# A change to a kernel

A Trainium2 kernel in raw Bass. Each change is traced through the code before it is run; then its result is given, and at the end why.

## The inputs

From the reference program:

~~~python
D_MODEL = 1024
BATCH = 1
SEQ = 512
DEPTH = 2
N_EVEN = (DEPTH + 1) // 2
N_ODD = DEPTH // 2
D_FF = 2816
POOL_WINDOWS = (2, 4, 8, 16)
POOL_GROUPS = len(POOL_WINDOWS)
POOL_DIM = D_MODEL // 2
POOL_GROUP_DIM = POOL_DIM // POOL_GROUPS
MLA_HEADS = 8
QK_NOPE_DIM = D_MODEL // 16
QK_ROPE_DIM = D_MODEL // 32
QK_HEAD_DIM = QK_NOPE_DIM + QK_ROPE_DIM
V_HEAD_DIM = D_MODEL // 16
Q_LORA_RANK = 3 * D_MODEL // 8
KV_LORA_RANK = D_MODEL // 4
ROPE_THETA = 10000.0
Q_BLOCK = 128
MIX_IN_EVEN = POOL_DIM + Q_LORA_RANK + KV_LORA_RANK + QK_ROPE_DIM
MIX_OUT_EVEN = POOL_DIM + MLA_HEADS * V_HEAD_DIM
CONV_DIM = D_MODEL
CONV_WIDTH = 3
NORM_EPS = 1e-6
DEPTH_2 = 1
MIX_WIDTH = D_MODEL
FNET_WIDTH = MIX_WIDTH // 2
FNET_GROUPS = 4
FNET_GROUP_DIM = FNET_WIDTH // FNET_GROUPS
HEAD_DIM = 64
N_Q_HEADS = (MIX_WIDTH - FNET_WIDTH) // HEAD_DIM
N_KV_HEADS = 2
GQA_GROUP = N_Q_HEADS // N_KV_HEADS
ATTN_WIDTH = N_Q_HEADS * HEAD_DIM
KV_WIDTH = N_KV_HEADS * HEAD_DIM
GRID_W = 64
def setup_inputs(seed=0):
    out = dict(first_inputs(seed))
    for name, value in second_inputs(seed + 1).items():
        if name != "x":
            out[name + "_2"] = value
    return out
def setup_inputs(seed=0):
    import zlib
    import numpy as np
    out = dict(_drawn_inputs(seed))
    spreads = {}
    factors = {'a_q_a_norm': 8.0,
     'a_kv_a_norm': 5.697,
     'a_q_head_norm': 8.0,
     'a_k_head_norm': 8.0,
     'ffn1_norm_2': 4.35,
     'mix_norm_2': 3.957,
     'fnet_b_2': 29.45,
     'q_norm_2': 8.0,
     'k_norm_2': 8.0,
     'ffn2_norm_2': 4.732}
    for name, (base, spread) in spreads.items():
        noise = np.random.default_rng([zlib.crc32(name.encode()), seed]).standard_normal(out[name].shape)
        drawn = base * np.exp(spread * noise) if base else spread * noise
        out[name] = __import__('jax').numpy.asarray(drawn.astype(out[name].dtype))
    for name, factor in factors.items():
        out[name] = (out[name] * factor).astype(out[name].dtype)
    return out
~~~

## The kernel

This version passes the check below. Parts that the changes do not touch are left out, as marked.

~~~python
import math
from contextlib import ExitStack
import numpy as np
import concourse.bass as bass
from concourse import mybir
from concourse.alu_op_type import AluOpType as ALU
F = mybir.dt.float32
R = mybir.dt.float32r
ACT = mybir.ActivationFunctionType
AX = mybir.AxisListType.X
T = 512
D = 1024
KT = D // 128
EPS = 1e-6
# ... lines 15 to 29 left out
class Queue:
    def __init__(self, sem):
        self.sem, self.count, self.items = sem, 0, []
    def __call__(self, fn, *waits, inc=True):
        self.items.append((fn, [w for w in flat(waits)], inc))
# ... lines 35 to 38 left out
    def play(self, eng):
        seen = {}
        for fn, waits, inc in self.items:
            for sem, value in waits:
# ... lines 43 to 48 left out
def flat(waits):
    for w in waits:
# ... lines 51 to 56 left out
class Ring:
# ... lines 58 to 61 left out
    def take(self):
        i = self.next % len(self.items)
        self.next += 1
        assert not self.held[i], "its last user is not yet named"
        self.held[i] = True
        waits, self.tokens[i] = self.tokens[i], []
        return i, self.items[i], waits
    def free(self, i, *tokens):
        self.held[i] = False
        self.tokens[i] += list(tokens)
def build(nc, a, out):
    with ExitStack() as ctx:
# ... lines 74 to 81 left out
        X = sb("X", [128, KT, T], F)
        Xh = sb("Xh", [128, KT, T], R)
        Xl = sb("Xl", [128, KT, T], R)
# ... lines 85 to 91 left out
        half = sb("half", [128, 32], F)
        rb = Ring([sb(f"rb{i}", [128, T], F) for i in range(2)])
# ... lines 94 to 97 left out
        r4s = Ring([sb(f"r4{i}", [128, 4], F) for i in range(4)])
        banks = Ring([ctx.enter_context(nc.psum_tensor(f"bank{i}", [128, 512], F)) for i in range(8)])
# ... lines 100 to 102 left out
        ident = col("ident", 0, 128)
        t_par = (s_par, 16)
        sp(lambda e: e.dma_start(par[:, :], a["par"]).then_inc(s_par, 16), inc=False)
        for t in range(KT):
            sp(lambda e, t=t: e.dma_start(X[:, t, :], a["xT"][t * 128:(t + 1) * 128, :]).then_inc(s_x, 16), inc=False)
        t_x = (s_x, 16 * KT)
        t_ones = pool(lambda e: e.memset(ones[:, :], 1.0))
        t_half = pool(lambda e: e.memset(half[:, :], -0.5))
        t_identR = act(lambda e: e.activation(identR[:, :], ident, ACT.Copy), t_par)
        t_maskR = act(lambda e: e.activation(maskR[:, :], col("mask", 0, 128), ACT.Copy), t_par)
        def chunks(w, k0, k1, n0, n1, per=None):
            n = n1 - n0
            per = per or min(4, CAP // n)
            got = []
            for k in range(k0, k1, per * 128):
                top = min(k1, k + per * 128)
                full = (top - k) // 128
                parts = []
                if full:
                    parts.append((128, 0, full, w[k:k + full * 128, n0:n1].rearrange("(k p) n -> p k n", p=128)))
                if rest := (top - k) % 128:
                    src = w[k + full * 128:top, n0:n1].rearrange("(k p) n -> p k n", k=1)
                    parts.append((rest, full, 1, src))
                got.append((parts, n, full + (rest > 0)))
            return got
        def chunks_ffn(wg, wu, wd):
            f, got = wg.shape[1], []
            for n0 in range(0, f, 256):
                n1 = min(f, n0 + 256)
                got += chunks(wg, 0, D, n0, n1, 4) + chunks(wu, 0, D, n0, n1, 4)
            for n0 in range(0, D, 256):
                got += chunks(wd, 0, f, n0, n0 + 256)
            return got
# ... lines 136 to 143 stand in the diff
            stream += chunks(a["a_w_q_up"][0], 0, 384, n0, n1)
        stream += chunks(a["a_w_pool"][0].rearrange("g c d -> (g c) d"), 0, 512, 0, 128)
        for n0 in range(0, D, 256):
            stream += chunks(a["a_w_out"][0], 0, D, n0, n0 + 256)
        for w in ("ffn2", "ffn1"):
            l = 0 if w == "ffn2" else 1
            stream += chunks_ffn(a[w + "_w_gate"][l], a[w + "_w_up"][l], a[w + "_w_down"][l])
        for m in range(KT):
            for part in (1, 2, 0):
                n0 = part * D + m * 128
                stream += chunks(a["c_w_in"][0], 0, D, n0, n0 + 128, 8)
        for n0 in range(0, D, 256):
            stream += chunks(a["c_w_out"][0], 0, D, n0, n0 + 256)
        stream += chunks_ffn(a["ffn2_w_gate"][1], a["ffn2_w_up"][1], a["ffn2_w_down"][1])
        stream += chunks_ffn(a["ffn1_w_gate_2"], a["ffn1_w_up_2"], a["ffn1_w_down_2"])
        for n0 in (1024, 512, 768, 0, 256):
            stream += chunks(a["w_in_2"], 0, D, n0, n0 + 256, 4)
        stream += chunks(a["dft_c"], 0, 128, 0, 256)
        stream += chunks(a["dft_cs"], 0, T, 0, T)
        stream += chunks(a["dft_ss"], 0, T, 0, T)
        stream += chunks(a["fnet_w_2"].rearrange("g c d -> (g c) d"), 0, 512, 0, 128)
        for n0 in range(0, D, 256):
# ... lines 166 to 172 left out
        def fetch():
# ... lines 174 to 179 left out
            waits, raw_used[r] = raw_used[r], []
            for rows, k0, nk, src in parts:
                dst = raw[r][0:rows, k0 * width:(k0 + nk) * width].rearrange("p (k n) -> p k n", n=width)
                sp(lambda e, dst=dst, src=src, r=r: e.dma_start(dst, src).then_inc(s_raw[r], 16), waits, inc=False)
                raw_fill[r] += 16
            landed[n] = (s_raw[r], raw_fill[r])
        def split():
# ... lines 187 to 194 left out
            for rows, k0, nk, _ in parts:
                sl = slice(k0 * width, (k0 + nk) * width)
                src, hi, lo = raw[r][0:rows, sl], wh[s][0:rows, sl], wl[s][0:rows, sl]
                th = act(lambda e, hi=hi, src=src: e.activation(hi, src, ACT.Copy), landed[n], freed)
                tl = dve(lambda e, hi=hi, lo=lo, src=src: e.tensor_tensor(lo, src, hi.bitcast(F), ALU.subtract),
                         th, landed[n], freed)
                tokens += [th, tl]
# ... lines 202 to 204 left out
        def use_chunk():
            n = pos["use"]
            pos["use"] += 1
            while pos["split"] <= min(n + AHEAD, len(stream) - 1):
                split()
            _, width, nk = stream[n]
            s = n % N_SPLIT
            h = wh[s][:, :].rearrange("p (k n) -> p k n", n=width) if CAP % width == 0 else \
                wh[s][:, 0:nk * width].rearrange("p (k n) -> p k n", n=width)
            l = wl[s][:, :].rearrange("p (k n) -> p k n", n=width) if CAP % width == 0 else \
                wl[s][:, 0:nk * width].rearrange("p (k n) -> p k n", n=width)
            return h, l, nk, ready.pop(n)
# ... lines 217 to 224 stand in the diff
        x_used = []
        def square_into(src, n, cell, *waits):
            p = src.shape[0]
            if n == 0:
                i, buf, w = acc.take()
                tok = act(lambda e: e.activation(buf[0:p, :], src, ACT.Square), *waits, w)
                return (i, buf, tok)
            i, buf, prev = cell
            j, s, w = sq.take()
            t1 = act(lambda e: e.activation(s[0:p, :], src, ACT.Square), *waits, w)
            t2 = dve(lambda e: e.tensor_tensor(buf[:, :], buf[:, :], s[:, :], ALU.add), t1, prev)
            sq.free(j, t2)
            return (i, buf, t2)
        def x_ready(t, tok, gain):
            xs["tok"][t] = tok
            if gain is not None:
                g = col(gain, t)
                th = act(lambda e: e.activation(Xh[:, t, :], X[:, t, :], ACT.Copy, scale=g), tok, x_used, t_par)
                tl = dve(lambda e: e.scalar_tensor_tensor(Xl[:, t, :], X[:, t, :], g, Xh[:, t, :].bitcast(F),
# ... lines 244 to 246 left out
        def token_stats(cells, n):
            b, bank, w = banks.take()
            got = []
            for c, (i, buf, tok) in enumerate(cells):
                for t in range(4):
                    tp = pe(lambda e, c=c, t=t, buf=buf: e.matmul(
                        bank[:, 4 * c + t:4 * c + t + 1], buf[:, t * 128:(t + 1) * 128], ones[:, 0:1],
                        start=True, stop=True), w, tok, t_ones)
                acc.free(i, tp)
            for c in range(len(cells)):
                k, v, wv = small.take()
                t1 = dve(lambda e, c=c, v=v: e.tensor_scalar(v[:, 0:4], bank[:, 4 * c:4 * c + 4], 1.0 / n[c], EPS,
                                                             ALU.mult, ALU.add), tp, wv)
                banks.free(b, t1)
                m, r4, wr = r4s.take()
                t2 = pool(lambda e, v=v, r4=r4: e.tensor_tensor(r4[:, :], v[:, 0:4], half[:, 0:4], ALU.pow),
                          t1, t_half, wr)
                small.free(k, t2)
                got.append((m, r4, t2))
            return got
        norm = {}
# ... lines 268 to 289 left out
        def proj(widths, kt, hook=None, hi=None, lo=None, dep=None, tail=128):
            hi, lo, dep = hi or Xh, lo or Xl, dep or (lambda k: x_split[k])
            held = [banks.take() for _ in widths]
            k, toks = 0, []
            first = True
            while k < kt:
                h, l, nk, tok = use_chunk()
                for kk in range(nk):
                    p = tail if k + kk == kt - 1 else 128
                    for m, wd in enumerate(widths):
                        b, bank, w = held[m]
                        sl = slice(m * 128, m * 128 + wd)
                        last = k + kk == kt - 1
                        tp = mm3(bank[0:wd, :], h[0:p, kk, sl], l[0:p, kk, sl], hi[0:p, k + kk, :], lo[0:p, k + kk, :],
                                 first, last, w, tok, dep(k + kk), inc=last or (kk == nk - 1 and m == len(widths) - 1))
                        if last:
                            toks.append(tp)
                    first = False
                chunk_done(tp)
                k += nk
                if hook:
                    hook()
            return [(b, bank, tp) for (b, bank, _), tp in zip(held, toks)], tp
# ... lines 313 to 320 left out
        def residual(hi, lo, kt, dep, factor, gain, tail=128):
# ... lines 322 to 339 left out
        def ffn(f, gain_next):
            nt = -(-f // 128)
            tail = f - (nt - 1) * 128
            with ExitStack() as scope:
                old = fence()
                Hh = sb(f"Hh{pos['use']}", [128, nt, T], R, scope)
                Hl = sb(f"Hl{pos['use']}", [128, nt, T], R, scope)
                tmp = Ring([sb(f"ft{pos['use']}_{i}", [128, T], F, scope) for i in range(3)], old)
                hdep = [None] * nt
                hook = hooks(None, stats_a, stats_b)
                for n0 in range(0, f, 256):
# ... lines 351 to 354 left out
                    for m, wd in enumerate(widths):
# ... lines 356 to 367 left out
                        t4 = dve(lambda e, A=A, B=B, wd=wd: e.tensor_tensor(A[0:wd, :], A[0:wd, :], B[0:wd, :],
                                                                           ALU.mult), t2, t3)
                        tmp.free(j, t4)
                        t5 = act(lambda e, A=A, ht=ht, wd=wd: e.activation(Hh[0:wd, ht, :], A[0:wd, :], ACT.Copy),
                                 t4, old)
                        t6 = dve(lambda e, A=A, ht=ht, wd=wd: e.tensor_tensor(
                            Hl[0:wd, ht, :], A[0:wd, :], Hh[0:wd, ht, :].bitcast(F), ALU.subtract), t5, t4, old)
                        tmp.free(i, t6)
                        hdep[ht] = [t5, t6]
                end_norm()
                x_used[:] = [last]
                residual(Hh, Hl, nt, lambda k: hdep[k], 0.5, gain_next, tail)
        def split_tile(hi, lo, src, scale, *waits, func=None):
            th = act(lambda e: e.activation(hi, src, ACT.Copy, scale=scale), *waits)
            tl = dve(lambda e: e.scalar_tensor_tensor(lo, src, scale, hi.bitcast(F), ALU.mult, ALU.subtract),
                     th, *waits)
            return [th, tl]
        def split_plain(hi, lo, src, *waits):
            th = act(lambda e: e.activation(hi, src, ACT.Copy), *waits)
            tl = dve(lambda e: e.tensor_tensor(lo, src, hi.bitcast(F), ALU.subtract), th, *waits)
# ... lines 388 to 400 stand in the diff
                q = slice(i * 128, i * 128 + 128)
                tp = mm3(bank[:, 0:n], QTh[:, q], QTl[:, q], KTh[:, 0:n], KTl[:, 0:n], True, not causal, w, deps,
                         inc=True)
                if causal:
                    tp = pe(lambda e: e.matmul(bank[:, n - 128:n], identR[:, :], maskR[:, :], start=False, stop=True),
                            t_identR, t_maskR)
                if i == 3:
# ... lines 408 to 423 stand in the diff
                for c in range(n // 128):
# ... lines 425 to 436 stand in the diff
                for j in range(4):
                    q0 = 128 * j if causal else 0
                    vh, vl, tv = V(j)
# ... lines 440 to 459 stand in the diff
                def s(name, shape, dt):
                    return sb("a_" + name, shape, dt, scope)
                RB = s("RB", [128, 10, T], R)
                QT = Ring([s(f"QT{i}", [128, 2, T], R) for i in range(2)], old)
                KTr = Ring([s(f"KT{i}", [128, 2, T], R) for i in range(2)], old)
                Vh = s("Vh", [128, 4, T], R)
                Vl = s("Vl", [128, 4, T], R)
                qtm = s("qtm", [128, 4, 8, 96], F)
                ktm = s("ktm", [128, 4, 8, 96], F)
                Pr = Ring([s(f"P{i}", [128, T], F) for i in range(3)], old)
                zf = Ring([s(f"zf{i}", [128, T], F) for i in range(2)], old)
                krT = s("krT", [32, T], F)
                up, T1, T2 = (s(n, [128, 528], F) for n in ("up", "T1", "T2"))
                krm = s("krm", [128, 4, 32], F)
                krr = s("krr", [128, 4, 32], F)
                krs = s("krs", [128, 4, 32], F)
                tabs = s("tabs", [128, 4, 4, 32], F)
                gcol = s("gcol", [128, 1], F)
# ... lines 478 to 484 left out
                for n, g in ((0, "gq"), (2, "gk")):
# ... lines 486 to 490 left out
                    t_tab.append(dve(lambda e, n=n, g2=g2: e.tensor_tensor(tabs[:, n + 1, :, 0:16], sin[:, :, 0:16], g2,
                                                                          ALU.mult), t_par, old))
                    t_tab.append(dve(lambda e, n=n, g1=g1: e.tensor_tensor(tabs[:, n + 1, :, 16:32], sin[:, :, 16:32],
                                                                          g1, ALU.mult), t_par, old))
                t_gc = dve(lambda e: e.tensor_tensor(gcol[:, :], col("kqcol", 0), col("kqcol", 1), ALU.mult), t_par, old)
                t_zero = [pool(lambda e, b=b: e.memset(b[:, 0:16], 0.0), old) for b in (up, T1, T2)]
                hook = hooks(None, stats_a, stats_b)
                lat = [None] * 5
                cells = [None, None]
                lath = [RB[:, i, :] for i in range(5)]
                latl = [RB[:, 5 + i, :] for i in range(5)]
                def latent(n, b, bank, tok):
                    _, r, tr = norm["rb"]
                    i, z, w = zf.take()
                    t1 = dve(lambda e: e.tensor_tensor(z[:, :], bank[:, :], r[:, :], ALU.mult), tok, tr, w)
                    banks.free(b, t1)
                    norm["uses"].append(t1)
                    g = col("qa", n) if n < 3 else col("kva", n - 3)
                    lat[n] = split_tile(lath[n], latl[n], z[:, :], g, t1, old, t_par)
# ... lines 510 to 525 stand in the diff
                    prev = pooled[g - 1][1] if g else t_zero
                    tu = dve(lambda e: e.tensor_tensor(up[:, 16:], bank[:, :], r[:, :], ALU.mult), tok, tr, prev, old)
                    banks.free(b, tu)
                    norm["uses"].append(tu)
                    src, dst, ts = up, T1, tu
                    for k in range(g + 1):
                        o = 1 << k
                        ts = dve(lambda e, src=src, dst=dst, o=o: e.tensor_tensor(
                            dst[:, 16:], src[:, 16:], src[:, 16 - o:528 - o], ALU.add), ts, prev, t_zero)
                        src, dst = dst, (T2 if dst is T1 else T1)
                    inv = col("inv", 16 * g, 16)
                    t1 = dve(lambda e: e.tensor_tensor(dst[:, 16:32], src[:, 16:32], inv, ALU.mult), ts, t_par)
                    t2 = dve(lambda e: e.tensor_tensor(dst[:, 16:32], dst[:, 16:32], up[:, 16:32], ALU.subtract), t1)
                    t3 = dve(lambda e: e.scalar_tensor_tensor(dst[:, 32:], src[:, 32:], 1.0 / (2 << g), up[:, 32:],
                                                              ALU.mult, ALU.subtract), ts)
                    ring = (QT, KTr)[g % 2]
                    i, buf, w = ring.take()
                    th = split_plain(buf[:, 0, :], buf[:, 1, :], dst[:, 16:], t2, t3, w)
                    pooled[g] = (ring, th, i, buf)
                def token_major(c, t, kt, k0, h, l, w, tok, n):
                    b, bank, wb = banks.take()
                    for k in range(kt):
                        sl = slice(t * 128, t * 128 + 128)
# ... lines 549 to 569 stand in the diff
                t_ssr = dve(lambda e: e.tensor_reduce(ssr[:, :], krs[:, :, :], AX, ALU.add), t2, old)
                def rotate(dst, src, tc, ts, shape, *waits):
                    i, A, wa = ra.take()
                    j, B, wb = rbb.take()
                    n = shape[1]
                    A, B = A[:, 0:n, :], B[:, 0:n, :]
                    u1 = dve(lambda e: e.tensor_tensor(A, src, tc, ALU.mult), *waits, wa)
                    u2 = dve(lambda e: e.tensor_tensor(B[:, :, 0:16], src[:, :, 16:32], ts[:, :, 0:16], ALU.mult),
                             *waits, wb)
                    u3 = dve(lambda e: e.tensor_tensor(B[:, :, 16:32], src[:, :, 0:16], ts[:, :, 16:32], ALU.mult),
                             *waits, wb)
                    u4 = dve(lambda e: e.tensor_tensor(dst, A, B, ALU.add), u1, u2, u3, *waits)
# ... lines 582 to 584 left out
                t_krr = rotate(krr[:, :, :], krm[:, :, :], tabs[:, 2], tabs[:, 3], [128, 4, 32], t1, t_tab, old)[1]
                vdep, kdep = [[] for _ in range(4)], [[] for _ in range(4)]
                for c in range(2):
                    h, l, _, tok = use_chunk()
                    hs = slice(4 * c, 4 * c + 4)
                    for t in range(4):
# ... lines 591 to 599 left out
                        u3 = dve(lambda e, t=t, s4=s4, hs=hs: e.tensor_reduce(ssk[:, t, hs], s4, AX, ALU.add), u2, old)
                        sq.free(i, u3)
                        vs = slice(256 * c, 256 * c + 256)
                        hi = Vh[:, t, vs].rearrange("p (h c) -> p h c", h=4)
                        lo = Vl[:, t, vs].rearrange("p (h c) -> p h c", h=4)
                        tv = split_tile(hi, lo, v4[:, :, 64:128], r1, tp, tk, old)
                        banks.free(b, u1, u2, *tv)
                        vdep[t] += tv
                        kdep[t] += [u1, u3]
                    chunk_done(tp)
                    w1 = dve(lambda e, hs=hs: e.tensor_tensor(vk[:, :, hs], ssk[:, :, hs],
                                                              bc(ssr[:, :], 2, [128, 4, 4]), ALU.add),
                             *kdep, t_ssr, old)
                    w2 = dve(lambda e, hs=hs: e.tensor_scalar(vk[:, :, hs], vk[:, :, hs], 1.0 / 96, EPS, ALU.mult,
                                                              ALU.add), w1)
                    w3 = pool(lambda e, hs=hs: e.tensor_tensor(rk[:, :, hs], vk[:, :, hs], half[:, 0:16].rearrange(
                        "p (a b) -> p a b", a=4), ALU.pow), w2, t_half, old)
                    kdep[c] = list(kdep[c]) + [w3]
                    if c == 0:
# ... lines 619 to 624 stand in the diff
                    hs = slice(h0, h0 + nh)
                    for t in range(4):
                        b, bank, tp = token_major(0, t, 3, 0, h, l, None, tok, nh * 96)
                        q4 = bank[:, 0:nh * 96].rearrange("p (h c) -> p h c", c=96)
                        u1 = act(lambda e, t=t, q4=q4, hs=hs: e.activation(qtm[:, t, hs, 0:64], q4[:, :, 0:64],
                                                                          ACT.Copy), tp, old)
                        i, sb_, w = sq.take()
                        s4 = sb_[:, 0:nh * 96].rearrange("p (h c) -> p h c", c=96)
                        u2 = act(lambda e, q4=q4, s4=s4: e.activation(s4, q4, ACT.Square), tp, w)
                        u3 = dve(lambda e, t=t, s4=s4, hs=hs: e.tensor_reduce(ssq[:, t, hs], s4, AX, ALU.add), u2, old)
                        sq.free(i, u3)
                        shape = [128, nh, 32]
                        tc, ts = bc(tabs[:, 0, t, :], 1, shape), bc(tabs[:, 1, t, :], 1, shape)
                        u4 = rotate(qtm[:, t, hs, 64:96], q4[:, :, 64:96], tc, ts, shape, u2, t_tab, old)
# ... lines 639 to 663 stand in the diff
                    ring, ths, i, buf = pooled[g]
                    b, bank, w = banks.take()
                    tp = mm3(bank[:, :], h[:, g, :], l[:, g, :], buf[:, 0, :], buf[:, 1, :], True, True, w, tok, ths,
                             inc=True)
                    ring.free(i, tp)
# ... lines 669 to 702 stand in the diff
            toks, last = [], None
            for mp in range(4):
                got, last = proj([128, 128], KT, dep=dep)
                for m, (b, bank, tok) in enumerate(got):
                    t = 2 * mp + m
                    tx = dve(lambda e, bank=bank, t=t: e.tensor_tensor(X[:, t, :], bank[:, :], X[:, t, :], ALU.add),
                             tok, xs["tok"][t], xs["busy"][t])
                    banks.free(b, tx)
                    toks.append(tx)
                    xs["acc"] = square_into(X[:, t, :], t, xs["acc"], tx)
                    xs["tok"][t] = tx
            x_used[:] = [last]
            for t in range(KT):
                g = col(gain_next, t)
                x_split[t] = split_tile(Xh[:, t, :], Xl[:, t, :], X[:, t, :], g, toks[t], x_used, t_par)
# ... lines 718 to 764 left out
        def mixer_fnet_gqa(gain_next):
            with ExitStack() as scope:
# ... lines 767 to 769 left out
                RB = s("RB", [128, 8, T], R)
# ... lines 771 to 795 left out
                def rotate(dst, src, tc, ts, n, *waits):
                    i, A, wa = ra.take()
                    j, B, wb = rbb.take()
                    A = A[:, 0:n * 64].rearrange("p (h c) -> p h c", c=64)
                    B = B[:, 0:n * 64].rearrange("p (h c) -> p h c", c=64)
                    u1 = dve(lambda e: e.tensor_tensor(A, src, tc, ALU.mult), *waits, wa)
                    us = []
                    for o in (0, 16, 32, 48):
                        p = o ^ 16
                        us.append(dve(lambda e, o=o, p=p: e.tensor_tensor(
                            B[:, :, o:o + 16], src[:, :, p:p + 16], ts[:, :, o:o + 16], ALU.mult), *waits, wb))
                    u4 = dve(lambda e: e.tensor_tensor(dst, A, B, ALU.add), u1, *us, *waits)
# ... lines 808 to 812 left out
                for blk in range(3):
# ... lines 814 to 866 left out
                    if blk == 0:
                        w1 = dve(lambda e: e.tensor_scalar(vk[:, :, :], ssk[:, :, :], 1.0 / 64, EPS, ALU.mult, ALU.add),
                                 *kdep, old)
                        w2 = pool(lambda e: e.tensor_tensor(rk[:, :, :], vk[:, :, :], half[:, 0:8].rearrange(
# ... lines 871 to 960 left out
                for g in range(4):
                    b, bank, w = banks.take()
                    tp = mm3(bank[:, :], h[:, g, :], l[:, g, :], RB[:, g, :], RB[:, 4 + g, :], True, True, w, tok,
                             mdep[g], inc=True)
                    bias = col("fb", g)
                    th = act(lambda e, g=g, bank=bank, bias=bias: e.activation(Xh[:, g, :], bank[:, :], ACT.Identity,
                                                                              bias=bias), tp, x_used, t_par)
                    tl = dve(lambda e, g=g, bank=bank, bias=bias: e.scalar_tensor_tensor(
                        Xl[:, g, :], bank[:, :], bias, Xh[:, g, :].bitcast(F), ALU.add, ALU.subtract),
                        th, tp, x_used, t_par)
                    ccdep[g] = [th, tl]
                    banks.free(b, th, tl)
                chunk_done(tp)
                def head(h):
                    def make():
                        p, off, kv = h // 2, 64 * (h % 2), h // 4
                        rows = slice(off, off + 64)
                        def V(j):
                            return (V2h[:, j, kv].rearrange("p a b -> p (a b)"),
                                    V2l[:, j, kv].rearrange("p a b -> p (a b)"), vdep[j])
                        return (QTs[rows, 0, p, :], QTs[rows, 1, p, :], KTs[rows, 0, kv, :], KTs[rows, 1, kv, :], V,
# ... lines 982 to 988 stand in the diff
            fetch()
        for t in range(KT):
            x_ready_late(t, t_x, "ffn1_0")
        ffn(2816, "mix_0")
        mixer_pool_mla("ffn2_0")
        ffn(2816, "ffn1_1")
        ffn(2816, "mix_1")
        mixer_conv("ffn2_1")
        ffn(2816, "ffn1_2")
        ffn(2752, "mix_2")
# ... lines 999 to 1002 left out
        _, r, tr = norm["rb"]
        with ExitStack() as scope:
            old = fence()
            fin = [sb(f"fin{t}", [128, T], F, scope) for t in range(KT)]
            for t in range(KT):
                tf = dve(lambda e, t=t: e.scalar_tensor_tensor(fin[t][:, :], X[:, t, :], col("final", t), r[:, :],
# ... lines 1009 to 1014 left out
        def _(e):
            sp.play(e)
            e.wait_ge(s_out, 16 * KT)
# ... lines 1018 to 1041 left out
    cc, sc = angles((pos % 64).astype(f), 32)
# ... lines 1043 to 1097 left out
~~~

## The check

Each version is built for the chip and then run in the instruction-level simulator with its race detector on. The run must end, and the outputs must be finite and agree with the reference within bounds. A version can fail by a data race, a semaphore race, a deadlock, NaN or inf, wrong values, a read of memory that it has not written, or a refusal by the build. The simulator fills memory that was never written with NaN and refuses most reads of bytes that still belong to an earlier tile.

## Change 1, to the kernel above

~~~diff
--- before.py
+++ after.py
@@ -136,8 +136,8 @@
         stream = []
         stream += chunks_ffn(a["ffn1_w_gate"][0], a["ffn1_w_up"][0], a["ffn1_w_down"][0])
         wi = a["a_w_in"][0]
-        for n0, n1 in ((512, 768), (768, 1024), (1024, 1184), (0, 256), (256, 512)):
-            stream += chunks(wi, 0, D, n0, n1, 4)
+        for n0, n1 in ((0, 256), (256, 512), (896, 1024), (1024, 1184), (512, 768), (768, 896)):
+            stream += chunks(wi, 0, D, n0, n1, 8 if n1 - n0 == 128 else 4)
         for n0 in (0, 512):
             stream += chunks(a["a_w_kv_up"][0], 0, 256, n0, n0 + 512)
         for n0, n1 in ((0, 288), (288, 576), (576, 768)):
@@ -217,8 +217,8 @@
         def chunk_done(token):
             split_used[(pos["use"] - 1) % N_SPLIT].append(token)
         def mm3(o, lh, ll, rh, rl, start, stop, *waits, inc=False, skip=False):
-            pe(lambda e: e.matmul(o, lh, rl, start=start, stop=False, skip_group_check=skip), *waits, inc=False)
-            pe(lambda e: e.matmul(o, ll, rh, start=False, stop=False, skip_group_check=skip), inc=False)
+            pe(lambda e: e.matmul(o, ll, rh, start=start, stop=False, skip_group_check=skip), *waits, inc=False)
+            pe(lambda e: e.matmul(o, lh, rl, start=False, stop=False, skip_group_check=skip), inc=False)
             return pe(lambda e: e.matmul(o, lh, rh, start=False, stop=stop, skip_group_check=skip), inc=inc)
         xs = {"tok": [None] * KT, "acc": None, "gain": None}
         x_split = [None] * KT
@@ -388,13 +388,13 @@
             return [th, tl]
         def bc(ap, axis, shape):
             return ap.unsqueeze(axis).to_broadcast(shape)
-        def attention(heads, causal, PT, Pr, mx, sc, t_sc, nb, L, Li, cc, ccdep, old):
+        def attention(heads, causal, PT, Pr, mx, sc, nb, L, Li, cc, ccdep, old, prep=None):
             PTh, PTl = PT
             pt_free = [list(old) for _ in range(4)]
             state = {}
             def scores(h, i):
                 if i == 0:
-                    state[h] = {"ops": heads[h](), "p": []}
+                    state[h] = {"ops": heads[h](), "p": [], "pt": []}
                 QTh, QTl, KTh, KTl, V, off, deps, done = state[h]["ops"]
                 n = 128 * (i + 1) if causal else T
                 b, bank, w = banks.take()
@@ -408,16 +408,20 @@
                     done(tp)
                 c = 4 * h + i
                 t1 = dve(lambda e: e.tensor_reduce(mx[:, c:c + 1], bank[:, 0:n], AX, ALU.max), tp, old)
-                s1 = sc(i, h)
+                s1, ts = sc(i, h)
                 t2 = dve(lambda e: e.scalar_tensor_tensor(nb[:, c:c + 1], mx[:, c:c + 1], -1.0, s1, ALU.mult,
-                                                          ALU.mult), t1, t_sc, old)
+                                                          ALU.mult), t1, ts, old)
                 j, P, wp = Pr.take()
                 t3 = act(lambda e: e.activation(P[:, 0:n], bank[:, 0:n], ACT.Exp, bias=nb[:, c:c + 1], scale=s1,
-                                                accum_out=L[:, c:c + 1]), t2, t_sc, wp, old)
+                                                accum_out=L[:, c:c + 1]), t2, ts, wp, old)
                 banks.free(b, t3)
+                state[h]["p"].append([j, P, n, t3])
+            def normalise(h, i):
+                p = state[h]["p"][i]
+                _, P, n, t3 = p
+                c = 4 * h + i
                 t4 = dve(lambda e: e.reciprocal(Li[:, c:c + 1], L[:, c:c + 1]), t3, old)
-                t5 = dve(lambda e: e.tensor_scalar(P[:, 0:n], P[:, 0:n], Li[:, c:c + 1], None, ALU.mult), t4, t3)
-                state[h]["p"].append((j, P, n, t5))
+                p[3] = dve(lambda e: e.tensor_scalar(P[:, 0:n], P[:, 0:n], Li[:, c:c + 1], None, ALU.mult), t4, t3)
             def turn(h, i):
                 j, P, n, tok = state[h]["p"][i]
                 b, bank, w = banks.take()
@@ -425,12 +429,18 @@
                     tp = pe(lambda e, c=c: e.transpose(bank[:, c * 128:(c + 1) * 128], P[:, c * 128:(c + 1) * 128],
                                                        ident), w, tok, t_par)
                 Pr.free(j, tp)
+                return b, bank, n, tp
+            def turned_high(h, i, b, bank, n, tp):
+                dh = PTh[:, 0:n // 128, i * 128:(i + 1) * 128]
+                src = bank[:, 0:n].rearrange("p (c q) -> p c q", q=128)
+                return act(lambda e: e.activation(dh, src, ACT.Copy), tp, pt_free)
+            def turned_low(h, i, b, bank, n, tp, th):
                 dh = PTh[:, 0:n // 128, i * 128:(i + 1) * 128]
                 dl = PTl[:, 0:n // 128, i * 128:(i + 1) * 128]
                 src = bank[:, 0:n].rearrange("p (c q) -> p c q", q=128)
-                ts = split_plain(dh, dl, src, tp, pt_free)
-                banks.free(b, *ts)
-                state[h].setdefault("pt", []).extend(ts)
+                tl = dve(lambda e: e.tensor_tensor(dl, src, dh.bitcast(F), ALU.subtract), th, tp, pt_free)
+                banks.free(b, th, tl)
+                state[h]["pt"] += [th, tl]
             def out(h):
                 QTh, QTl, KTh, KTl, V, off, deps, done = state[h]["ops"]
                 b, bank, w = banks.take()
@@ -440,20 +450,37 @@
                     tp = mm3(bank[:, q0:T], vh, vl, PTh[:, j, q0:T], PTl[:, j, q0:T], j == 0, j == 3, w, tv,
                              state[h]["pt"], inc=True)
                     pt_free[j] = [tp]
+                return b, bank, off, tp
+            def put(h, b, bank, off, tp):
                 rows = slice(off, off + 64)
                 t = 4 + h // 2
                 ts = split_plain(cc[0][rows, t, :], cc[1][rows, t, :], bank[rows, :], tp, x_used)
                 banks.free(b, *ts)
                 ccdep[t] += ts
             n, ahead = 4 * len(heads), len(Pr.items)
+            if prep:
+                prep(0)
+                prep(1)
             for k in range(ahead):
                 scores(*divmod(k, 4))
-            for k in range(n):
-                turn(*divmod(k, 4))
-                if k % 4 == 3:
-                    out(k // 4)
+                normalise(*divmod(k, 4))
+            for k in range(n + 1):
+                h, i = divmod(k, 4)
+                b = turn(h, i) if k < n else None
+                o = None
+                if i == 0 and k:
+                    o = out(h - 1)
+                th = turned_high(h, i, *b) if b else None
                 if k + ahead < n:
                     scores(*divmod(k + ahead, 4))
+                if prep and i == 1 and h + 2 < len(heads):
+                    prep(h + 2)
+                if b:
+                    turned_low(h, i, *b, th)
+                if 0 < k and k + ahead - 1 < n and k + ahead - 1 >= ahead:
+                    normalise(*divmod(k + ahead - 1, 4))
+                if o:
+                    put(h - 1, *o)
         def mixer_pool_mla(gain_next):
             with ExitStack() as scope:
                 old = fence()
@@ -510,16 +537,6 @@
                     c = int(n >= 3)
                     cells[c] = square_into(z[:, :], n if n < 3 else n - 3, cells[c], t1)
                     zf.free(i, *lat[n], (act.sem, act.count))
-                got = proj([128, 128], KT, hook=hook)[0] + proj([128, 128], KT, hook=hook)[0]
-                for n in range(4):
-                    latent(n, *got[n])
-                got, _ = proj([128, 32], KT)
-                latent(4, *got[0])
-                b, bank, tok = got[1]
-                _, r, tr = norm["rb"]
-                t_kr = dve(lambda e, bank=bank, r=r: e.tensor_tensor(krT[:, :], bank[0:32, :], r[0:32, :], ALU.mult), tok, tr, old)
-                banks.free(b, t_kr)
-                norm["uses"].append(t_kr)
                 pooled = [None] * 4
                 def pool_group(g, b, bank, tok):
                     _, r, tr = norm["rb"]
@@ -549,21 +566,32 @@
                         tp = mm3(bank[:, 0:n], lath[k0 + k][:, sl], latl[k0 + k][:, sl], h[:, k, 0:n], l[:, k, 0:n],
                                  k == 0, k == kt - 1, wb, tok, lat[k0 + k], inc=k == kt - 1)
                     return b, bank, tp
+                got = proj([128, 128], KT, hook=hook)[0] + proj([128, 128], KT, hook=hook)[0]
+                for g in range(4):
+                    pool_group(g, *got[g])
+                got, _ = proj([128], KT)
+                latent(3, *got[0])
+                got, _ = proj([128, 32], KT)
+                latent(4, *got[0])
+                b, bank, tok = got[1]
+                _, r, tr = norm["rb"]
+                t_kr = dve(lambda e, bank=bank, r=r: e.tensor_tensor(krT[:, :], bank[0:32, :], r[0:32, :], ALU.mult),
+                           tok, tr, old)
+                banks.free(b, t_kr)
+                norm["uses"].append(t_kr)
                 got, _ = proj([128, 128], KT)
-                for g in range(2):
-                    pool_group(g, *got[g])
-                got, last = proj([128, 128], KT)
-                st = token_stats(cells, [384, 256])
-                (mq, r4q, tq), (mk, r4k, tk) = st
-                for g in range(2, 4):
-                    pool_group(g, *got[g - 2])
+                [(mk, r4k, tk)] = token_stats(cells[1:], [256])
+                for n in range(2):
+                    latent(n, *got[n])
+                got, last = proj([128], KT)
+                latent(2, *got[0])
                 x_used[:] = [last]
                 end_norm()
                 b, bank, w = banks.take()
                 for t in range(4):
-                    tp = pe(lambda e, t=t: e.transpose(bank[:, 32 * t:32 * t + 32], krT[:, 128 * t:128 * t + 128],
+                    tp = pe(lambda e, t=t, bank=bank: e.transpose(bank[:, 32 * t:32 * t + 32], krT[:, 128 * t:128 * t + 128],
                                                        ident[0:32, 0:32]), w, t_kr, t_par)
-                t1 = act(lambda e: e.activation(krm[:, :, :], bank[:, 0:128].rearrange("p (t c) -> p t c", t=4),
+                t1 = act(lambda e, bank=bank: e.activation(krm[:, :, :], bank[:, 0:128].rearrange("p (t c) -> p t c", t=4),
                                                 ACT.Copy), tp, old)
                 banks.free(b, t1)
                 t2 = act(lambda e: e.activation(krs[:, :, :], krm[:, :, :], ACT.Square), t1, old)
@@ -619,6 +647,22 @@
                         rk0 = w3
                 rk1 = w3
                 r4s.free(mk, rk1, *vdep)
+                def finish_keys():
+                    kfin = []
+                    for t in range(4):
+                        rkb = bc(rk[:, t, :], 2, [128, 8, 64])
+                        x1 = dve(lambda e, t=t, rkb=rkb: e.tensor_tensor(ktm[:, t, :, 0:64], ktm[:, t, :, 0:64], rkb,
+                                                                        ALU.mult), kdep, rk0, rk1)
+                        x2 = dve(lambda e, t=t: e.tensor_tensor(ktm[:, t, :, 64:96], bc(krr[:, t, :], 1, [128, 8, 32]),
+                                                                bc(rk[:, t, :], 2, [128, 8, 32]), ALU.mult),
+                                 t_krr, rk0, rk1, old)
+                        kfin += [x1, x2]
+                    return kfin
+                [(mq, r4q, tq)] = token_stats(cells[:1], [384])
+                y1 = dve(lambda e: e.tensor_tensor(r2q[:, :], r4q[:, :], r4q[:, :], ALU.mult), tq, old)
+                y5 = dve(lambda e: e.tensor_scalar(r1q[:, :], r4q[:, :], 96 ** -0.5, None, ALU.mult), tq, old)
+                r4s.free(mq, y1, y5)
+                t_sc, sc_later = {}, []
                 qdep = [[] for _ in range(4)]
                 for h0, nh in ((0, 3), (3, 3), (6, 2)):
                     h, l, _, tok = use_chunk()
@@ -639,25 +683,22 @@
                         banks.free(b, u1, u2, *u4)
                         qdep[t] += [u1, u3, u4[1]]
                     chunk_done(tp)
-                kfin = []
-                for t in range(4):
-                    rkb = bc(rk[:, t, :], 2, [128, 8, 64])
-                    x1 = dve(lambda e, t=t, rkb=rkb: e.tensor_tensor(ktm[:, t, :, 0:64], ktm[:, t, :, 0:64], rkb,
-                                                                    ALU.mult), kdep, rk0, rk1)
-                    x2 = dve(lambda e, t=t: e.tensor_tensor(ktm[:, t, :, 64:96], bc(krr[:, t, :], 1, [128, 8, 32]),
-                                                            bc(rk[:, t, :], 2, [128, 8, 32]), ALU.mult),
-                             t_krr, rk0, rk1, old)
-                    kfin += [x1, x2]
-                y1 = dve(lambda e: e.tensor_tensor(r2q[:, :], r4q[:, :], r4q[:, :], ALU.mult), tq, old)
-                y2 = dve(lambda e: e.tensor_tensor(vq[:, :, :], ssq[:, :, :], bc(r2q[:, :], 2, [128, 4, 8]), ALU.mult),
-                         y1, qdep, old)
-                y3 = dve(lambda e: e.tensor_scalar(vq[:, :, :], vq[:, :, :], 1.0 / 96, EPS, ALU.mult, ALU.add), y2)
-                y4 = pool(lambda e: e.tensor_tensor(rq[:, :, :], vq[:, :, :], half[:, :].rearrange(
-                    "p (a b) -> p a b", a=4), ALU.pow), y3, t_half, old)
-                y5 = dve(lambda e: e.tensor_scalar(r1q[:, :], r4q[:, :], 96 ** -0.5, None, ALU.mult), tq, old)
-                t_sc = dve(lambda e: e.tensor_tensor(sc[:, :, :], rq[:, :, :], bc(r1q[:, :], 2, [128, 4, 8]), ALU.mult),
-                           y4, y5, old)
-                r4s.free(mq, y1, y5)
+                    if h0 == 0:
+                        kfin = finish_keys()
+                    hn = slice(0, 4 * nh)
+                    y2 = dve(lambda e, hs=hs, nh=nh: e.tensor_tensor(vq[:, :, hs], ssq[:, :, hs],
+                                                                    bc(r2q[:, :], 2, [128, 4, nh]), ALU.mult),
+                             y1, qdep, old)
+                    y3 = dve(lambda e, hs=hs: e.tensor_scalar(vq[:, :, hs], vq[:, :, hs], 1.0 / 96, EPS, ALU.mult,
+                                                              ALU.add), y2)
+                    y4 = pool(lambda e, hs=hs, hn=hn: e.tensor_tensor(rq[:, :, hs], vq[:, :, hs], half[:, hn].rearrange(
+                        "p (a b) -> p a b", a=4), ALU.pow), y3, t_half, old)
+                    sc_later.append((hs, nh, y4))
+                for hs, nh, y4 in sc_later:
+                    ts = dve(lambda e, hs=hs, nh=nh: e.tensor_tensor(sc[:, :, hs], rq[:, :, hs],
+                                                                    bc(r1q[:, :], 2, [128, 4, nh]), ALU.mult), y4, y5, old)
+                    for h in range(hs.start, hs.stop):
+                        t_sc[h] = ts
                 ccdep = [[] for _ in range(KT)]
                 h, l, _, tok = use_chunk()
                 for g in range(4):
@@ -669,34 +710,35 @@
                     ccdep[g] = split_tile(Xh[:, g, :], Xl[:, g, :], bank[:, :], col("pscale", g), tp, x_used, t_par)
                     banks.free(b, *ccdep[g])
                 chunk_done(tp)
+                made = {}
                 def head(h):
-                    def make():
-                        res = []
-                        for ring, tm, dep, gain in ((QT, qtm, qdep, None), (KTr, ktm, kfin, gcol)):
-                            b, bank, w = banks.take()
-                            for t in range(4):
-                                tp = pe(lambda e, t=t, tm=tm, bank=bank: e.transpose(bank[0:96, t * 128:(t + 1) * 128],
-                                                                         tm[:, t, h, :], ident), w, dep, t_par)
-                            i, buf, wr = ring.take()
-                            hi, lo = buf[0:96, 0, :], buf[0:96, 1, :]
-                            if gain is None:
-                                ts = split_plain(hi, lo, bank[0:96, :], tp, wr)
-                            else:
-                                ts = split_tile(hi, lo, bank[0:96, :], gain[0:96, 0:1], tp, wr, t_gc)
-                            banks.free(b, *ts)
-                            res.append((ring, i, hi, lo, ts))
-                        (rq_, iq, qh, ql, tq_), (rk_, ik, kh, kl, tk_) = res
-                        def done(tok):
-                            rq_.free(iq, tok)
-                            rk_.free(ik, tok)
-                        def V(j):
-                            vs = slice(128 * (h // 2), 128 * (h // 2) + 128)
-                            return Vh[:, j, vs], Vl[:, j, vs], vdep[j]
-                        return qh, ql, kh, kl, V, 64 * (h % 2), [tq_, tk_], done
-                    return make
+                    return lambda: made[h]
+                def prep(h):
+                    res = []
+                    for ring, tm, dep, gain in ((QT, qtm, qdep, None), (KTr, ktm, kfin, gcol)):
+                        b, bank, w = banks.take()
+                        for t in range(4):
+                            tp = pe(lambda e, t=t, tm=tm, bank=bank: e.transpose(bank[0:96, t * 128:(t + 1) * 128],
+                                                                     tm[:, t, h, :], ident), w, dep, t_par)
+                        i, buf, wr = ring.take()
+                        hi, lo = buf[0:96, 0, :], buf[0:96, 1, :]
+                        if gain is None:
+                            ts = split_plain(hi, lo, bank[0:96, :], tp, wr)
+                        else:
+                            ts = split_tile(hi, lo, bank[0:96, :], gain[0:96, 0:1], tp, wr, t_gc)
+                        banks.free(b, *ts)
+                        res.append((ring, i, hi, lo, ts))
+                    (rq_, iq, qh, ql, tq_), (rk_, ik, kh, kl, tk_) = res
+                    def done(tok):
+                        rq_.free(iq, tok)
+                        rk_.free(ik, tok)
+                    def V(j):
+                        vs = slice(128 * (h // 2), 128 * (h // 2) + 128)
+                        return Vh[:, j, vs], Vl[:, j, vs], vdep[j]
+                    made[h] = (qh, ql, kh, kl, V, 64 * (h % 2), [tq_, tk_], done)
                 lat_used = [(pe.sem, pe.count)]
                 attention([head(h) for h in range(8)], True, (RB[:, 0:4, :], RB[:, 4:8, :]), Pr, mx,
-                          lambda i, h: sc[:, i, h:h + 1], t_sc, nb, L, Li, (Xh, Xl), ccdep, old + lat_used)
+                          lambda i, h: (sc[:, i, h:h + 1], t_sc[h]), nb, L, Li, (Xh, Xl), ccdep, old + lat_used, prep)
                 dep = lambda k: ccdep[k]
                 mixer_out(dep, gain_next)
         def mixer_out(dep, gain_next):
@@ -982,7 +1024,7 @@
                                 off, [qt_dep[p], kt_dep[kv]], lambda tok: None)
                     return make
                 attention([head(h) for h in range(8)], False, (RB[:, 0:4, :], RB[:, 4:8, :]), Pr, mx,
-                          lambda i, h: sc[:, i, h:h + 1], t_sc, nb, L, Li, (Xh, Xl), ccdep,
+                          lambda i, h: (sc[:, i, h:h + 1], t_sc), nb, L, Li, (Xh, Xl), ccdep,
                           old + [(pe.sem, pe.count)])
                 mixer_out(lambda k: ccdep[k], gain_next)
         for _ in range(N_RAW):
~~~

### Trace

1. Hunks in order:
   - The `wi` column order changes, and 128-wide slices use 8 row tiles per chunk.
   - `mm3` swaps its first two products.
   - `attention` loses `t_sc`, gains `prep`, and `sc` returns a pair.
   - `normalise` is split from `scores`. `turn` is split into `turn`, `turned_high` and `turned_low`. `out` is split into `out` and `put`. The driver loop runs n+1 trips.
   - In the pool mixer the projections are reordered and `token_stats` is called twice. The krT closures bind `bank=bank`.
   - `finish_keys` moves into the query loop, and the query scale chain runs per head group.
   - `head` becomes a lookup of `made`, filled by `prep`. The GQA caller returns `(sc, t_sc)`.

2. Do stream and consumers agree? The layout is pool 0:512, q 512:896, kv 896:1152, rope 1152:1184. The stream gives 0:256, 256:512, 896:1024, 1024:1184, 512:768, 768:896. The consumers are two `proj([128, 128])` for pool 0..3, `proj([128])` for latent 3, `proj([128, 32])` for latent 4 and krT, `proj([128, 128])` for latents 0 and 1, and `proj([128])` for latent 2. They match. The chunk counts are 2+2+1+2+2+1 = 10, as before. An 8x128 chunk has 1024 columns, the shape that `c_w_in` already uses. In `proj([128])`, nk is 8 and the last kk increments, so `chunk_done(tp)` holds a real token.

3. `mm3`: the first matmul now reads `ll, rh`. All waits sit on this first matmul, and they name both halves of each operand. `start=start` stays on the first and `stop=stop` on the third. Only the rounding order changes.

4. Do the accumulators survive the new order? Latent 3 calls `square_into(..., 0, cells[1])` and takes an `acc` slot. Latent 4 adds to it. `token_stats(cells[1:], [256])` frees it. Then latents 0, 1, 2 build `cells[0]`, which `token_stats(cells[:1], [384])` reads after the kv loop. Nothing printed takes `acc` between. The old code held two at once, so the ring has room. `zf` is freed with the split tokens and the current `act.count`, which covers the Square that reads z.

5. Norm lifetime: `pool_group`, `latent` and `t_kr` all append to `norm["uses"]` before `end_norm()`. `x_used[:] = [last]` takes the token of the final `proj([128])`, behind every other read of Xh on the PE. Matmuls complete in program order, as the Trainium skill's TensorE page says. The krT write now also carries `old`.

6. Closures run later, in `play`, so a captured loop name is a danger. The krT transposes used a late `bank`. Before, the takes up to the last pool `bank` were 8 + 12 + 4 = 24, a multiple of 8, so the late name met the same bank. The new `token_stats` adds one take, making 25. Both krT lambdas now have `bank=bank`, so they keep the allocated bank. The new lambdas in the scale chain bind `hs`, `nh`, `hn`. `prep`, `normalise` and `turned_*` capture locals of their own call. Lines 591 to 599 are left out.

7. Query scales: for nh=3, `half[:, 0:12]` reshapes to [128,4,3], matching `rq[:, :, hs]`; for nh=2 it is 8 columns. y2 waits on y1 and the current `qdep`, which has this group's u3. y3 waits y2, y4 waits y3, and `ts` waits y4 and y5. `t_sc` gets heads 0-2, 3-5 and 6-7. `r4s.free(mq, y1, y5)` names both readers of r4q.

8. `finish_keys` runs after the first query chunk, when `rk0`, `rk1`, `t_krr` and `kdep` are all assigned. Its waits are those of the removed block. `kfin` exists before `prep`.

9. QT and KTr have two slots each. The pool loop frees all four before `attention`. `prep(0)` and `prep(1)` fill both. Is slot 0 free for `prep(2)`? It is issued at k=1. `scores(0,3)` was issued at k=0 (0+3) and called `done(tp)`. In general `done` of head h is at k=4h, `prep(h+2)` at 4h+1, and `scores(h+2,0)` at 4h+5. The last prep is head 7 at k=21. The `assert not self.held[i]` holds.

10. Probability ring, 3 slots: the prologue scores and normalises 0, 1, 2. At k=0 `turn(0)` frees, then `scores(3)` takes. At k=1 `scores(4)`, then `normalise(3)`. Trip k normalises k+2, so `turn(3)` at k=3 has the token from k=1. At k=28 `scores(31)`; at k=29 `normalise(31)`. The slot is rewritten only after the transpose token, which waited for `p[3]`. That covers the in-place multiply. Removing t3 from the multiply's waits is covered, since t4 waits t3 and the multiply waits t4.

11. PT reuse: could head h overwrite PT before `out(h-1)` reads it? At k=4h the order is `turn(h,0)`, which touches only P and a bank; then `out(h-1)`, which sets each `pt_free[j] = [tp]`; then `turned_high(h,0)`, which waits all four. At k=4 every entry of head 0's `pt` is present, `turned_low(0,3)` having come at k=3. The first writes wait for `lat_used`, the PE count behind all latent reads of RB.

12. Banks: trip 4h takes turn, out and scores; trip 4h+1 takes turn, scores and two in prep. Round robin over 8 never reaches a held one. `turned_low` waits `th` before DVE reads the bank that ACT read, and `banks.free(b, th, tl)` names both. `put` does the same through `split_plain`. In `scores` the bank goes free on t3, which follows t1 through t2.

13. Trip k=32 has h=8, i=0: `b` is None, `out(7)` and `put(7)` run, and the other branches are guarded. GQA passes no `prep`; its `head(h)` still returns a maker, and its `sc` returns two values as `s1, ts` wants.

14. Deadlock: every wait in the new code names a token already issued to a queue, so issue order is a valid order of execution.

15. Weighing: no fault was found. The riskiest new access is the write of PTh by `turned_high` at k=4h beside the delayed `out(h-1)`; `pt_free[j] = [tp]`, issued just before, closes it. Next is the krT bank, closed by `bank=bank`. The remaining doubt is in the lines left out. The forecast is that the version passes.

Verdict before the run: it passes the check (chance of passing: 90 in 100).

### Result

The version passed the check.

## Why change 1 passed

A near version failed with a data race:

~~~text
PsumBankConflict: PSUM bank conflict (core 0): Activation READ(bank4) and the earlier PE WRITE(bank4) both use PSUM bank 4, partitions 0-31, and nothing orders them: the earlier instruction is PE instruction #1848 and engine Activation is only synchronized with PE instructions through #1842.
Prior Instruction I-3581 :  PE Matmult out=[dt.float32@bank4_set:[[512, 128], [1, 512]]] in=[dt.float32r@wh0_set+512:[[1024, 128], [1, 512]], dt.float32r@a_RB_set+2048:[[5120, 128], [1, 128]]] start_tensor_calc=False stop_tensor_calc=True tile_size=(128, 128) tile_position=(0, 0)  update:S[s_pe]++1
[cut]
~~~

From that version to this one:

~~~diff
--- before.py
+++ after.py
@@ -590,7 +590,7 @@
                 b, bank, w = banks.take()
                 for t in range(4):
-                    tp = pe(lambda e, t=t: e.transpose(bank[:, 32 * t:32 * t + 32], krT[:, 128 * t:128 * t + 128],
+                    tp = pe(lambda e, t=t, bank=bank: e.transpose(bank[:, 32 * t:32 * t + 32], krT[:, 128 * t:128 * t + 128],
                                                        ident[0:32, 0:32]), w, t_kr, t_par)
-                t1 = act(lambda e: e.activation(krm[:, :, :], bank[:, 0:128].rearrange("p (t c) -> p t c", t=4),
+                t1 = act(lambda e, bank=bank: e.activation(krm[:, :, :], bank[:, 0:128].rearrange("p (t c) -> p t c", t=4),
                                                 ACT.Copy), tp, old)
                 banks.free(b, t1)
~~~

The place most easily broken is the krT block. Its lambdas run later, in `play`, so an unbound `bank` means whatever the mixer's `bank` last held: the take of the last pool group (g = 3).

From the krT take to that one, the old code makes 8 takes for keys and values, 12 for queries and 4 for pooling. That is 24, a multiple of the 8 banks, so the late name met the right bank by luck. The change puts `token_stats(cells[:1], [384])` in between, making 25, one bank further on. `bank=bank` in both lambdas keeps the bank that was taken.

The near version lacks only that. Its message shows a PE write to bank4 from `wh0_set+512` and `a_RB_set+2048`. The latter is RB row 4, latent 4, token tile 0, so this is the last matmul of the first `token_major` in the key/value loop, the take right after krT's. The Activation side is likely the `krm` copy. It waits for the transposes, likely #1842, and six matmuls (two latents, three each) lead to #1848. The transposes' token, issued before those matmuls, cannot order the copy's read of bank 4 after them.

The count of takes comes from the code. The rule that two engines on one bank and quadrant need ordering is in the message and in the Trainium skill's PSUM page.

On a chip. No chip run of this version is shown, and a pass in the simulator leaves that open.

The trace in hindsight. The forecast was right. Step 6 decided it: its "24, a multiple of 8" and "making 25" recount correctly, and it names both `bank=bank` bindings. Two side remarks are false, without effect on the verdict. Step 5 says that the krT write "now also" carries `old`, but the removed line already had it. Step 10 speaks of removing t3 from the multiply's waits, but the new line in `normalise` still ends with `t4, t3)`. The near run supports step 6's offset of one bank; the pass settles, for the simulator only, the doubts over the acc ring and the reordered attention loop. Step 4's room in `acc` rested on the old code holding two slots at once, since the ring's size is left out, and step 6's eight key/value takes rested on left-out lines, which the message's operands now support. Step 15 ranked the PTh write above the krT bank; the near version broke at the latter.

To carry over. When a change adds or moves a take from a round-robin bank ring, check every deferred lambda that names a bank without binding it, and recount the takes up to that name's last assignment modulo the ring size.
